# A change to a kernel

A Trainium2 kernel in Tile. Each change is traced through the code before it is run; then its result is given, and at the end why.

## The inputs

From the reference program:

~~~python
D_MODEL = 2048
BATCH = 1
SEQ = 512
DEPTH = 1
CHUNK = 64
PLE_DIM = 256
EPS = 1e-6
ATT_HEAD_DIM = 64
ATT_WIDTH = D_MODEL // 2
ATT_HEADS = ATT_WIDTH // ATT_HEAD_DIM
BAND_CHUNKS = 9
MAX_REL_DIST = 256
GLA_HEADS = 4
GLA_WIDTH = D_MODEL // 2
GLA_DV = GLA_WIDTH // GLA_HEADS
GLA_KEY_WIDTH = GLA_WIDTH // 2
GLA_DK = GLA_KEY_WIDTH // GLA_HEADS
GLA_GATE_RANK = 16
GLA_GATE_TAU = 16.0
MIX_WIDTH = ATT_WIDTH + GLA_WIDTH
IN_SPLITS = (ATT_WIDTH, ATT_WIDTH, ATT_WIDTH,
             GLA_KEY_WIDTH, GLA_KEY_WIDTH,
             GLA_WIDTH, GLA_WIDTH,
             GLA_GATE_RANK)
IN_PROJ_WIDTH = sum(IN_SPLITS)
D_FF = 5632
CONV_WIDTH = 3
kernel_name = "hybrid_chunked_attn_gla_convffn_ple"
_drawn_inputs = setup_inputs
def setup_inputs(seed: int = 0) -> dict:
    key = jax.random.key(seed)
    ks = jax.random.split(key, 20)
    f32 = jnp.float32
    def nrm(k, shape, scale):
        return jax.random.normal(k, shape, f32) * scale
    def gain(k, shape):
        return 1.0 + 0.05 * jax.random.normal(k, shape, f32)
    return {
        "x": nrm(ks[0], (BATCH, SEQ, D_MODEL), 1.0),
        "p": nrm(ks[1], (DEPTH, BATCH, SEQ, PLE_DIM), 1.0),
        "norm_mix_w": gain(ks[2], (DEPTH, D_MODEL)),
        "w_in": nrm(ks[3], (DEPTH, D_MODEL, IN_PROJ_WIDTH), D_MODEL ** -0.5),
        "att_rel_bias": nrm(ks[4], (DEPTH, ATT_HEADS, 2 * MAX_REL_DIST + 1), 0.3),
        "w_gla_gate_up": nrm(ks[5], (DEPTH, GLA_GATE_RANK, GLA_KEY_WIDTH), GLA_GATE_RANK ** -0.5),
        "b_gla_gate": nrm(ks[6], (DEPTH, GLA_KEY_WIDTH), 0.5),
        "gla_norm_w": gain(ks[7], (DEPTH, GLA_DV)),
        "w_out": nrm(ks[8], (DEPTH, MIX_WIDTH, D_MODEL), MIX_WIDTH ** -0.5),
        "norm_ffn_w": gain(ks[9], (DEPTH, D_MODEL)),
        "w_ffn_up": nrm(ks[10], (DEPTH, D_MODEL, 2 * D_FF), D_MODEL ** -0.5),
        "w_ffn_conv": nrm(ks[11], (DEPTH, CONV_WIDTH, 2 * D_FF), CONV_WIDTH ** -0.5),
        "b_ffn_conv": nrm(ks[12], (DEPTH, 2 * D_FF), 0.02),
        "w_ffn_down": nrm(ks[13], (DEPTH, D_FF, D_MODEL), D_FF ** -0.5),
        "norm_ple_w": gain(ks[14], (DEPTH, D_MODEL)),
        "w_ple_gate": nrm(ks[15], (DEPTH, D_MODEL, D_MODEL), D_MODEL ** -0.5),
        "w_ple_proj": nrm(ks[16], (DEPTH, PLE_DIM, D_MODEL), PLE_DIM ** -0.5),
        "final_norm_w": gain(ks[17], (D_MODEL,)),
    }
def setup_inputs(seed=0):
    import zlib
    import numpy as np
    out = dict(_drawn_inputs(seed))
    spreads = {}
    factors = {'gla_norm_w': 2.707, 'b_ffn_conv': 4.21, 'norm_ple_w': 21.289, 'att_rel_bias': 3.219}
    for name, (base, spread) in spreads.items():
        noise = np.random.default_rng([zlib.crc32(name.encode()), seed]).standard_normal(out[name].shape)
        drawn = base * np.exp(spread * noise) if base else spread * noise
        out[name] = __import__('jax').numpy.asarray(drawn.astype(out[name].dtype))
    for name, factor in factors.items():
        out[name] = (out[name] * factor).astype(out[name].dtype)
    return out
~~~

## The kernel

This version passes the check below. Parts that the changes do not touch are left out, as marked.

~~~python
from contextlib import ExitStack
import concourse.bass as bass
import concourse.tile as tile
from concourse import mybir
from concourse.masks import make_identity
from concourse._compat import with_exitstack
F32 = mybir.dt.float32
F32R = mybir.dt.float32r
I32 = mybir.dt.int32
AF = mybir.ActivationFunctionType
ALU = mybir.AluOpType
P = 128
T = 512
# ... lines 14 to 25 left out
PRODUCTS = {"P1": ("L11", "R11", "A"), "P2": ("L12", "R21", "B"), "P6": ("S2", "N2", "A"), "P5": ("S1", "N1", "C"),
            "P7": ("S3", "T3", "A"), "P3": ("S4", "R22", "C"), "P4": ("L22", "T4", "A"),
            "PP": ("L11", None, None)}
PRODUCT_OPERANDS = ("R11", "R21", "N2", "N1", "T3", "R22", "T4")
PLAIN = ("P1", "P2", "P6", "P5", "P7", "P3", "P4")
HALVES = ("P1", "P2", "P6", "P7", "P4", "P5", "P3")
RINGS = {"wr": ("r0", "r1", "r2")}
FRONT_RINGS = {"u": ("u0", "u1"), "c": ("c0",), "x": ("r6",)}
BACK_RINGS = {"u": ("u2", "u3", "u0", "u1"), "c": ("c1", "c2", "c0"), "x": ("x0", "x1")}
PAIR_TAGS = ("r3", "r4", "r5", "r6", "r7", "u0", "u1", "c0")
LATE = ("c1", "x0", "x1", "u2", "u3", "c2", "r8")
@with_exitstack
def encoder_block(ctx: ExitStack, tc: tile.TileContext, A, out):
    nc = tc.nc
    PSUM = bass.MemoryType.PSUM
    cp = ctx.enter_context(tc.tile_pool(name="const", bufs=1))
    tp = ctx.enter_context(tc.tile_pool(name="tmp", bufs=1))
    pg = ctx.enter_context(tc.tile_pool(name="pages", bufs=1))
    dp = ctx.enter_context(tc.tile_pool(name="dram", bufs=1, space=bass.MemoryType.DRAM))
    hp = ctx.enter_context(tc.tile_pool(name="h", bufs=1))
    pctx = ExitStack()
    pm = pctx.enter_context(tc.tile_pool(name="pm", bufs=4, space=PSUM))
    pa = pctx.enter_context(tc.tile_pool(name="pa", bufs=4, space=PSUM))
    class InOrder:
        def __init__(self, engine):
            self.engine, self.on = engine, False
        def __getattr__(self, name):
            f = getattr(self.engine, name)
            def call(*args, **kw):
                ins = f(*args, **kw)
                if self.on:
                    tc.keep_in_program_order(ins)
                return ins
            return call
    vec, act, ten = InOrder(nc.vector), InOrder(nc.scalar), InOrder(nc.tensor)
    syn, pool = InOrder(nc.sync), InOrder(nc.gpsimd)
    def in_order(on, loads=False):
        for e in (vec, act, ten):
            e.on = on
        syn.on = pool.on = loads
    ident = cp.tile([P, P], F32, name="ident")
    make_identity(nc, ident)
    ones = cp.tile([P, P], F32, name="ones")
    nc.gpsimd.memset(ones, 1.0)
    epst = cp.tile([P, 1], F32, name="epst")
# ... lines 71 to 77 stand in the diff
    rtok = cp.tile([P, TT], F32, name="rtok")
    cw = cp.tile([P, 2 * FB, 4], F32, name="cw")
    counts = {}
    rings = dict(RINGS)
    def use_rings(new):
        rings.update(new)
        for ring in new:
            counts[ring] = 0
    def page(ring, name, dt=F32, shape=(P, 1024)):
        tags = rings[ring]
        i = counts.get(ring, 0)
        counts[ring] = i + 1
        tag = tags[i % len(tags)]
        return page_pool(tag).tile(list(shape), dt, tag=tag, name=name)
    late = []
    def page_pool(tag):
        return late[0] if tag in LATE else pg
    aux = [lambda name: pa.tile([P, T], F32, tag="aux", name=name)]
    def psum_mm(name):
        return pm.tile([P, T], F32, tag="mm", name=name)
    def psum_aux(name):
        return aux[0](name)
    chores, hold = [], [1]
    def weight_pages(shift=72):
        i = counts.get("w", 0)
        counts["w"] = i + 1
        o = i % 3 * 1024 + shift
        return w_all[:, o:o + 1024], w_all[:, 3136 + o:4160 + o]
    def wtile(src, name, parts=1, between=None):
        n = src.shape[1]
        raw = page("wr", name + "_r")
        hi, lo = weight_pages()
        w = n // parts
        for i in range(parts):
            if i and between is not None:
                between()
            c = slice(i * w, (i + 1) * w)
            syn.dma_start(raw[:, c], src[:, c])
            if i == 0 and between is not None:
                vec.tensor_copy(hi[:, c], raw[:, c])
            else:
                act.activation(hi[:, c], raw[:, c], AF.Copy)
            vec.tensor_tensor(lo[:, c], raw[:, c], hi[:, c].bitcast(F32), ALU.subtract)
        for _ in range(hold[0]):
# ... lines 122 to 128 left out
    def proj(po, srcs, acts, name, order=None):
# ... lines 130 to 132 left out
        tiles = {}
        for i, kt in enumerate(order):
            h = kt // per
            if h not in tiles:
                tiles[h] = srcs[h] if isinstance(srcs[h], tuple) else wtile(srcs[h], f"{name}_{h}")
            hi, lo = tiles[h]
            o = (kt % per) * P
            mm3(po, hi[:, o:o + P], lo[:, o:o + P], acts[kt], i == 0, i == nk - 1)
    def split(dst, src):
        nc.scalar.activation(dst[:, 0, :], src, AF.Copy)
        nc.vector.tensor_tensor(dst[:, 1, :], src, dst[:, 0, :].bitcast(F32), ALU.subtract)
    def split_scaled(dst, src, col):
        nc.scalar.activation(dst[:, 0, :], src, AF.Copy, scale=col)
        nc.vector.scalar_tensor_tensor(dst[:, 1, :], src, col, dst[:, 0, :].bitcast(F32), ALU.mult, ALU.subtract)
    def sq_acc(src, first, cl=slice(0, T)):
        if first:
            act.activation(acc[:, cl], src, AF.Square)
        else:
            s = tp.tile([P, T], F32, tag="sq", name="sq")[:, cl]
            act.activation(s, src, AF.Square)
            vec.tensor_tensor(acc[:, cl], acc[:, cl], s, ALU.add)
    def rstd_tok(parts, n, dst):
        nt = parts[0].shape[1] // P
        ms = psum_aux("ms")
        for t in range(nt):
            for i, sumsq in enumerate(parts):
                ten.matmul(ms[:, t:t + 1], sumsq[:, t * P:(t + 1) * P], ones[:, 0:1],
                                 start=i == 0, stop=i == len(parts) - 1)
        w = tp.tile([P, 4 * TT], F32, tag="tok", name="tok", bufs=2)
        a, y, t = w[:, 0:nt], w[:, TT:TT + nt], w[:, 2 * TT:2 * TT + nt]
        vec.tensor_scalar(a, ms[:, 0:nt], 1.0 / n, EPS, ALU.mult, ALU.add)
        act.activation(y, a, AF.Sqrt)
        vec.reciprocal(y, y)
        vec.tensor_tensor(t, y, y, ALU.mult)
        vec.scalar_tensor_tensor(t, t, -0.5, a, ALU.mult, ALU.mult)
        vec.scalar_tensor_tensor(dst, t, 1.5, y, ALU.add, ALU.mult)
    def spread_root(pb, rt):
        for t in range(rt.shape[1]):
            ten.matmul(pb[:, t * P:(t + 1) * P], rt[:, t:t + 1].broadcast_to([P, P]), ident, start=True, stop=True)
    def rstd_bc(rt):
        nt = rt.shape[1]
        pb = psum_aux("pb")[:, :nt * P]
        spread_root(pb, rt)
        return pb
    def rstd_wide(ones_r, parts, n, dst, a):
        c = parts[0].shape[1]
        ms = psum_aux("msw")[:, :c]
        for i, q in enumerate(parts):
            ten.matmul(ms, ones_r, q, start=i == 0, stop=i == len(parts) - 1)
        act.activation(dst, ms, AF.Ln, scale=1.0 / n, bias=epst)
        t = tp.tile([P, T], F32, tag="dg", name="nwt")[:, :c]
        vec.tensor_scalar(a, ms, 1.0 / n, EPS, ALU.mult, ALU.add)
        act.activation(dst, dst, AF.Exp, scale=-0.5)
        vec.tensor_tensor(t, dst, dst, ALU.mult)
        vec.scalar_tensor_tensor(t, t, -0.5, a, ALU.mult, ALU.mult)
        vec.scalar_tensor_tensor(dst, t, 1.5, dst, ALU.add, ALU.mult)
    w_all = hp.tile([P, 6 * 1024 + 136], F32R, name="w")
    h_all = hp.tile([P, 8 * 2048], F32R, name="h1")
    def h_view(kt):
        return h_all[:, 1024 * kt:1024 * kt + 1024].rearrange("p (h t) -> p h t", h=2)
    pairs = [pg.tile([P, 2, T], F32, tag=t, name=f"pair_{t}") for t in PAIR_TAGS]
    def xslot(i, name):
        return pairs[i % 8][:, i // 8, :]
    cols = cp.tile([P, 4 * KD + 6], F32, name="cols")
    nmix, nffn, nple, nfin = (cols[:, i * KD:(i + 1) * KD] for i in range(4))
    bgate = cols[:, 4 * KD:4 * KD + 4]
    gnw = cols[:, 4 * KD + 4:4 * KD + 6]
    h1 = []
    first = xslot(0, "x0_0")
    nc.scalar.dma_start(cols, A["cols"])
# ... lines 203 to 213 stand in the diff
        h1.append(h)
        return xt
    def first_values(src, second):
        ps = [psum_mm(f"v0_{t}") for t in range(TT)]
        for kp in range(KD // 2):
            if kp == 4:
                gate_weights()
            xs = []
            if kp > 0:
                xs.append(load_input(2 * kp))
            hi, lo = wtile(src[0, kp], f"wv0_{kp}", 2 if kp < 2 else 1,
                           (lambda: xs.append(load_input(0))) if kp == 0 else None)
            xs.append(load_input(2 * kp + 1))
            sq_acc(xs[0], kp == 0)
            sq_acc(xs[1], False)
            if kp == KD // 2 - 1:
                in_order(True)
                for j in range(4):
                    value_sum_begin("S1", j)
                first_stats()
            values_page(ps, hi, lo, kp)
        next(second)
        values_out(ps, 0, [gt(f"t{t}") for t in range(TT)])
    def values_page(ps, hi, lo, kp):
        for j in range(2):
            kt = 2 * kp + j
# ... lines 240 to 246 stand in the diff
        for t in ts:
            act.activation(tiles[t], ps[t], AF.Copy, scale=rtok[:, t:t + 1])
            pool.dma_start(vgd[2 * c:2 * c + 2, :, t].rearrange("h p v -> p h v"),
                                tiles[t].rearrange("p (h v) -> p h v", h=2))
    def first_stats():
        rstd_tok([acc], D, rtok)
        gate_rank()
        act.activation(rb, rstd_bc(rtok), AF.Copy)
        gate_rank_sum()
    xa = []
    def scratch(name, shape):
        return dp.tile(list(shape), F32, name=name)
    def operand_scratch(name, kb):
        n = (min(4, kb), kb - 4)
        return {(op, g): dp.tile([P, n[g] * 256], F32, name=f"{name}_{op}{g}") for op in OPS for g in range(2)}
    def store_operand(xd, op, k, src):
        c = k % 4 * 256
        nc.sync.dma_start(xd[op, k // 4][:, c:c + 256], src)
    def store_pair(xd, k, a, b, t=None):
        t = (page("x", "tp") if t is None else t).rearrange("p (o t) -> p o t", o=4)
        a0, a1, b0, b1 = a[:, 0:256], a[:, 256:512], b[:, 0:256], b[:, 256:512]
        ops = dict(R11=a0, R21=b0, R22=b1, N1=t[:, 0, :], T3=t[:, 1, :], N2=t[:, 2, :], T4=t[:, 3, :])
        def store(*names):
            for op in names if xd else ():
                store_operand(xd, op, k, ops[op])
        store("R11", "R21", "R22")
        vec.tensor_tensor(ops["N1"], a0, a1, ALU.subtract)
        store("N1")
        vec.tensor_tensor(ops["T3"], b1, a1, ALU.subtract)
        store("T3")
        vec.scalar_tensor_tensor(ops["N2"], ops["N1"], -1.0, b1, ALU.mult, ALU.subtract)
        store("N2")
        vec.scalar_tensor_tensor(ops["T4"], ops["N2"], -1.0, b0, ALU.mult, ALU.subtract)
        store("T4")
        return ops
    H_TAGS = [(op, g) for g in range(2) for op in ("N1", "T3", "T4", "R22")]
    def xtile(op, g, name, dt=F32R):
        if (op, g) not in H_TAGS:
            return xa[0].tile([P, 2, 1024], dt, tag=f"{op}{g}", name=name)
        c = 2048 * H_TAGS.index((op, g))
        return h_all[:, c:c + 2048].rearrange("p (h n) -> p h n", h=2)
    mixd = operand_scratch("mix", 8)
# ... lines 289 to 291 left out
    def aux_bank(name):
        nbank[0] += 1
        return pp_.tile([P, T], F32, tag=aux_tags[nbank[0] % len(aux_tags)], name=name)
    class Stage:
        def __init__(self, name, units, kb, xd, weights, after, sums, edge, last=PLAIN, begin=None, begin_at=0,
# ... lines 297 to 302 left out
            n = len(units)
            how = [ends[0] or edge] * 2 + [sums] * (n - 4) + [ends[1] or edge] * 2
            self.units = [Unit(self, u, last if i >= n - 2 else PLAIN, how[i])
                          for i, u in enumerate(units)]
            for i in range(n):
                self.units[i].pos = i
            if single:
                self.groups = [[u] for u in self.units]
                return
            self.units[0].first = True
            for i in range(2):
                self.units[i].head = i
                self.units[n - 2 + i].last = i
            self.groups = [self.units[:2]] + [[u] for u in self.units[2:-2]] + [self.units[-2:]]
# ... lines 317 to 320 left out
        def load(self, op, g):
            w = self.n[g] * 256
            t = xtile(op, g, f"{self.name}_{op}{g}")
            self.x[op, g] = t
            load = nc.sync.dma_start(t[:, 1, :w].bitcast(F32), self.xd[op, g][:, :w])
            if self is wo and op == "N2":
# ... lines 327 to 330 left out
        def split_page(self, op, g):
            t = self.x[op, g] = xtile(op, g, f"{self.name}_{op}{g}")
            act.activation(t[:, 0], self.page, AF.Copy)
            vec.tensor_tensor(t[:, 1], self.page, t[:, 0].bitcast(F32), ALU.subtract)
        def split(self, op, g, body=True, tails=(0, 1)):
# ... lines 336 to 338 left out
            if body:
                act.activation(t[:, 0, :w], raw.bitcast(F32), AF.Copy)
                vec.tensor_tensor(raw, raw.bitcast(F32), t[:, 0, :w].bitcast(F32), ALU.subtract)
            if self.chained and g == 1:
                for i in tails:
                    c, src = slice(512 + 256 * i, 768 + 256 * i), self.tail[i][op]
                    act.activation(t[:, 0, c], src, AF.Copy)
# ... lines 346 to 349 left out
    class Unit:
        def __init__(self, stage, u, order, sums):
# ... lines 352 to 365 left out
            self.left = dict(A=4, B=1, C=2)
# ... lines 367 to 400 left out
    def sum_begin(unit, name):
        q = {"S1": "L21", "S3": "L21", "S2": "L11", "S4": "L12"}[name]
        sumd[unit, name] = scratch(f"{unit.stage.name}{unit.u}_{name}", (P, 1152))[:, :unit.stage.kb * P]
# ... lines 404 to 408 left out
    def sum_chores(units):
        todo = [(u, name) for u in units for name in ("S1", "S3", "S2", "S4")]
# ... lines 411 to 450 left out
    def prep_high(i, own=None):
# ... lines 452 to 459 left out
        if i + 1 < len(steps):
            nxt, p = steps[i + 1]
            q = PRODUCTS[p][0]
            if (nxt is unit or nxt.paired) and (q != "S4" or "P6" in nxt.w) and (unit, q) != (front.units[6], "S2"):
# ... lines 464 to 466 left out
        key = name
        if unit.sums != "memory":
            key = {"S4": "S2"}.get(name, "L21" if name == "S3" and unit.sums != "dma" else name)
        raw = unit.w[key]
        hi, lo = own or weight_pages(places.get(i, 24))
        act.activation(hi[:, :n], raw[:, :n], AF.Copy)
        unit.w[prod] = hi, lo
        return unit, key, hi[:, :n], lo[:, :n], raw[:, :n]
    def prep_low(p):
        if p:
            unit, key, hi, lo, raw = p
            vec.tensor_tensor(lo, raw, hi.bitcast(F32), ALU.subtract)
            used(unit, key)
    banks = [f"b{i}" for i in range(3)]
    def bank(name):
        tag = banks.pop(0)
        return tag, pp_.tile([P, T], F32, tag=tag, name=name)
    def product(unit, prod, at=None, between=None):
        if prod == "PP":
            return embedding(unit)
        _, op, b = PRODUCTS[prod]
# ... lines 488 to 492 left out
        st = unit.stage
        kb = st.kb
        for p in range(3):
            for k in range(kb):
                if p * kb + k == at:
                    between()
                x = st.piece(op, k)[:, p % 2]
# ... lines 500 to 502 left out
    def collect(unit, prod):
# ... lines 504 to 517 left out
        if quarter not in unit.have:
            unit.have.add(quarter)
            act.activation(dst, t, AF.Copy, scale=float(sign))
# ... lines 521 to 525 left out
    x_in = A["x"].rearrange("(s m) p t -> m p s t", s=2)
    streams = [x_in] + [scratch(f"x{i}d", (8, P, 2, T)) for i in (1, 3)]
    h2d, h3d = operand_scratch("h2", 8), operand_scratch("h3", 8)
    gd = [operand_scratch(f"g{i}", n // 2) for i, n in enumerate(CHUNKS)]
    x3d = scratch("x3d", (8, P, 2, T))
    def load_x(src, unit):
        unit.xs = page("c", "xs").rearrange("p (s t) -> p s t", s=2)
        load = nc.sync.dma_start(unit.xs, src[unit.u])
        if unit.stage is wo and unit.pos < 3:
# ... lines 535 to 538 left out
    def squares(unit, at, c=slice(0, T)):
        def square(s):
            if unit.first and s == 0:
                act.activation(acc[:, c], unit.xs[:, s, c], AF.Square)
            else:
                sqt[unit, s] = tp.tile([P, T], F32, tag=("sq", "dg")[s], name="sq")[:, c]
# ... lines 545 to 549 left out
        return [(at + i, j, lambda f=f, s=s: f(s)) for i, j, f, s in ((0, 2, square, 0), (1, 2, square, 1), (1, k, add, 0), (2, k, add, 1))]
    sqt = {}
    def weighted(col, unit):
        m = unit.u
        for s in range(2):
            act.activation(unit.o[:, s, :], unit.xs[:, s, :], AF.Copy, scale=col[:, m + 8 * s:m + 8 * s + 1])
    def last_quarter(nxt, col):
        def quarter(unit, name):
# ... lines 558 to 560 left out
            if name == "C11":
                t = page("x", "tp").rearrange("p (o t) -> p o t", o=4)
# ... lines 563 to 566 left out
            def scale():
                act.activation(unit.o[:, s, c], unit.xs[:, s, c], AF.Copy, scale=col[:, m + 8 * s:m + 8 * s + 1])
# ... lines 569 to 578 left out
    def after_norm(dst, xd, col):
        def after(unit):
            if unit.last is not None:
                return [(1, 0, lambda: nc.sync.dma_start(dst[unit.u], unit.xs))] + squares(unit, 6 + unit.last * 2)
            return [(0, 1, lambda: residual(dst, unit)), (1, 2, lambda: weighted(col, unit)),
                    (2, 1, lambda: store_pair(xd, unit.u, unit.o[:, 0, :], unit.o[:, 1, :]))] + squares(unit, 3 + (unit.head == 1))
# ... lines 585 to 590 left out
    held = {}
    def after_up(unit):
# ... lines 593 to 607 left out
        def join():
            ci, k, second = unit.slot
            if second:
                store_pair(gd[ci], k, held[0], unit.c[:, 1, :])
# ... lines 612 to 620 left out
    def weigh_block(u, xs, s):
        act.activation(xs[:, s, :], xs[:, s, :], AF.Copy, scale=nfin[:, u + 8 * s:u + 8 * s + 1])
# ... lines 623 to 631 left out
    stages = [Stage("wo", list(range(8)), 8, mixd, blk2(A["w_out"]), after_norm(streams[1], h2d, nffn), "s3", "dma", ends=("memory", None),
                    begin=lambda u: load_x(streams[0], u), begin_at=10, chained=True)]
    order, f0, slots = [], 0, {}
    for ci, n in enumerate(CHUNKS):
# ... lines 636 to 641 left out
    stages.append(Stage("up", order, 8, h2d, lambda f, q: A["w_up"][f + FB * (q[1] == "2"), int(q[2]) - 1], after_up,
                        "dma", "dma", ends=("memory", None), chained=True, pace=(22, 5.8), late={-FB: -1, -3: 2, -2: 6, -1: 12}))
    stages[0].quarter = last_quarter(lambda: stages[3], nffn)
    for u in stages[1].units:
        u.slot = slots[u.u]
# ... lines 647 to 653 left out
    def embedding(unit):
        hi, lo = unit.w["PP"]
        done = {}
        def multiply(i):
            pp = done[i] = psum_aux("pp")
# ... lines 659 to 661 left out
        def move(i):
            if i % 2 == 0:
                o = pg.tile([P, 1024], F32, tag="u1", name="pp_o") if (unit.u, i) == (1, 2) else page("c", "pp_o")
                done["o"] = o.rearrange("p (s t) -> p s t", s=2)
            act.activation(done["o"][:, i % 2, :], done[i], AF.Copy)
            if i % 2:
                m = 4 * unit.u + i - 1
                nc.gpsimd.dma_start(ppd[m % 8:m % 8 + 2, m // 8].rearrange("m p t -> p m t"), done["o"])
# ... lines 670 to 678 left out
        wo.split_page("N2", 0)
        move(2)
        move(3)
    def load_bias(h):
        for s in range(2):
            for r, n in ((slice(0, 64), T - CHUNK), (slice(64, P), T)):
                nc.sync.dma_start(bias[0][r, s, :n], A["bias"][h + s, r, :n])
    TILES = ((3,), (2,), (1, 0))
    att, bias = [], []
    ypair = []
    def attend(unit):
        b, M = unit.u, {}
        o = unit.o
        def tile_(name, cols, dt=F32, tag=None, bufs=1):
            return att[0].tile([P, cols], dt, tag=tag or name, name=name, bufs=bufs)
        def load_e():
            load_bias(2 * b)
        def load_v():
            M["V"] = tile_("va", T).rearrange("p (k v) -> p k v", k=TT)
            nc.sync.dma_start(M["V"], vad[b])
        def high():
            for n in ("Q", "Kh", "Kl"):
                for s in range(2):
                    M[n, s] = tile_(f"{n}{s}", T + 64, F32R)[:, 16:16 + T] if n == "Q" else tile_(f"{n}{s}", T, F32R)
            for s in range(2):
                a = slice(s * 64, s * 64 + 64)
                act.activation(M["Q", s][a], o[a, 0, :], AF.Copy, scale=0.125)
                for r in (a, slice(64 - s * 64, 128 - s * 64)):
                    act.activation(M["Kh", s][r], o[a, 1, :], AF.Copy)
        def low():
            for s in range(2):
                a, z = slice(s * 64, s * 64 + 64), slice(64 - s * 64, 128 - s * 64)
                vec.scalar_tensor_tensor(M["Q", s][z], o[a, 0, :], 0.125, M["Q", s][a].bitcast(F32), ALU.mult, ALU.subtract)
                vec.tensor_tensor(M["Kl", s][a], o[a, 1, :], M["Kh", s][a].bitcast(F32), ALU.subtract)
        def low_copy():
            for s in range(2):
                a, z = slice(s * 64, s * 64 + 64), slice(64 - s * 64, 128 - s * 64)
                act.activation(M["Kl", s][z], M["Kl", s][a].bitcast(F32), AF.Copy)
        def scores(h):
            for s in range(2):
                psc = M["psc", s, h] = psum_aux("psc")
                for i, qt in enumerate(TILES[h]):
                    w = slice(256 * i, 256 * i + max(P * (qt + 1), 256))
                    nn = w.stop - w.start
                    ql = M["Q", s][:, qt * P:(qt + 1) * P]
                    ten.matmul(psc[:, w], ql, M["Kh", s][:, :nn], start=True, stop=False)
                    ten.matmul(psc[:, w], ql, M["Kl", s][:, :nn], start=False, stop=True)
        def soft(h):
            t, at = (tile_("scb", 768) if h == 1 else tile_("sc", 1024)), 0
            for s in range(2):
                for i, qt in enumerate(TILES[h]):
                    n = P * (qt + 1)
                    sc = M["sc", s, qt] = t[:, at:at + n]
                    mx = M["mx", s, qt] = tile_("mx", 4, bufs=8)
                    at += n
                    vec.tensor_tensor_reduce(sc, M["psc", s, h][:, 256 * i:256 * i + n], bias[0][:, s, T - n:T], 1.0, -3.0e38,
                                             ALU.add, ALU.max, mx[:, 0:1])
                    vec.tensor_scalar(mx[:, 1:2], mx[:, 0:1], -1.0, None, ALU.mult)
                    act.activation(sc, sc, AF.Exp, bias=mx[:, 1:2], accum_out=mx[:, 2:3])
        def normal(h):
            for s in range(2):
                for qt in TILES[h]:
                    sc, mx = M["sc", s, qt], M["mx", s, qt]
                    vec.reciprocal(mx[:, 3:4], mx[:, 2:3])
                    vec.tensor_scalar(sc, sc, mx[:, 3:4], None, ALU.mult)
        def turn(h):
            for s in range(2):
                ptr = M["ptr", s] = psum_aux("ptr")
                for i, qt in enumerate(TILES[h]):
                    for kt in range(qt + 1):
                        ten.transpose(ptr[:, (2 * i + kt) * P:(2 * i + kt + 1) * P], M["sc", s, qt][:, kt * P:(kt + 1) * P], ident)
        def evict(h):
            n = 3 * P if h else T
            if h < 2:
                M["PTt"] = tile_("PT", 3 * T)
# ... lines 754 to 763 stand in the diff
                        ten.matmul(M["y"][s * 64:(s + 1) * 64, qt * P:(qt + 1) * P], M["V"][:, kt, s * 64:(s + 1) * 64],
                                   M["PT", h][:, s, o:o + P], start=kt == 0, stop=kt == qt)
        def result():
# ... lines 767 to 778 stand in the diff
        g = unit.u - 8
        unit.on = page("x" if g == 0 else "c", "on").rearrange("p (s t) -> p s t", s=2)
        nc.sync.dma_start(unit.on, ond[g])
    def after_gates(unit):
        g = unit.u - 8
        def times():
            vec.tensor_tensor(unit.o, unit.o, unit.on, ALU.mult)
        def pair():
            ops = store_pair(mixd if g < 2 else None, 4 + g, unit.o[:, 0, :], unit.o[:, 1, :])
            if g >= 2:
                tails[g - 2] = ops
        load = [] if g == 2 else [(0, 0, lambda: load_on(unit))]
        return load + [(0, 1, lambda: act.activation(unit.o, unit.o, AF.Silu)), (2 * (g in (1, 2)), 2, times), (2 * (g in (1, 2)), 3, pair)]
    def front_weights(u, q):
        j = ({"1": u, "2": 8 + u}[q[1]] if u < 8 else 24 + 2 * (u - 8) + (q[1] == "2") if u < 12 else
             {"1": 20, "2": 16}[q[1]] + u - 12)
        return A["w_blk"][j, int(q[2]) - 1]
    front = Stage("in", [12, 13, 14, 15] + list(range(12)), 8, None, front_weights,
                  lambda u: (attend if u.u < 8 else after_gates if u.u < 12 else linear)(u), "dma",
                  "dma", single=True, late={-4: 6, -12: 3, -11: 2, -10: 1})
    embed = Stage("pp", [0, 1, 2, 3], 8, None, lambda u, q: A["w_ple_proj"][u], lambda u: [], "dma", "dma", single=True)
    for u in embed.units:
        u.order, u.uses, u.made = ("PP",), dict(L11=1), set()
    for ci, n in enumerate(CHUNKS):
        stages.append(Stage(f"dn{ci}", list(range(8)), n // 2, gd[ci], blk2(A[f"w_dn{ci}"]),
                            after_add if ci < 2 else after_norm(streams[2], h3d, nple),
                            "dve", "dma", begin=(lambda u: load_x(streams[1], u)) if ci == 2 else None, begin_at=0, late={},
                            ends=("memory" if ci != 1 else None, "memory" if ci == 2 else None)))
    stages.append(Stage("pg", list(range(8)), 8, h3d, blk2(A["w_ple_gate"]), after_gate, "dma", "dma", last=HALVES, ends=("memory", None),
                        begin=load_gate, begin_at=9, chained=True, pace=(15, 5.3), late={-8: 1}))
    summed = [u for st in (stages[0], stages[1], stages[2], stages[5], stages[4]) for u in st.units if u.sums == "memory"]
    assert [u.stage.name for u in summed[::2]] == ["wo", "up", "dn0", "pg", "dn2", "dn2"]
    stages[4].quarter = last_quarter(lambda: stages[7], nple)
    stages[0].tail = tails
    stages[:0] = [front, embed]
    wo = stages[2]
    units = [u for st in stages for u in st.units]
    steps = []
    base = {}
    for st in stages:
        for group in st.groups:
            base[group[0]] = base[group[-1]] = len(steps)
            steps += [(u, p) for p in group[0].order for u in group]
            for u in group:
                u.paired = len(group) > 1
            need = [[(u, name) for name in (NEEDS[u.sums] if u.stage is not embed else ("L11",))] for u in group]
            wanted += [e for es in zip(*need) for e in es]
    places = {}
    def place(i):
        places[i + (1 - i) % 3] = 0
    for unit, at in ((front.units[13], 1), (front.units[14], -2)):
        place(base[unit] + at)
    plain = [i for i, (_, p) in enumerate(steps) if p == "PP"]
    for i in plain:
# ... lines 833 to 842 stand in the diff
        i0 = base[a.units[-1]]
        for n, p in enumerate(PLAIN):
            op = PRODUCTS[p][1]
            for g in range(2):
                start = 2 * n + 2 + g
                if g and b.chained:
                    start = max(start, 5)
                at = 2 * n + (11 if g else 8)
                k = 3
                if g and b.chained and op in ("R21", "T4"):
                    at, k = max(at, 15), 0 if op == "R21" else 3
                if b.chained and op == "N1":
                    at = 17 + g
                agenda[i0 + start].append((0, lambda b=b, op=op, g=g: b.load(op, g)))
                agenda[i0 + at].append((k, lambda b=b, op=op, g=g: b.split(op, g)))
    i0 = base[front.units[-1]]
    for op, loads, splits, tail in (("R11", (1, 1), ((7, 9), (8, 9)), (8, 1)), ("R21", (6, 6), ((9, 3), (9, 3)), (10, 1)),
                                    ("N2", (None, 7), (None, (10, 3)), (12, 1)), ("N1", (7, 8), ((12, 3), (13, 3)), (14, 1)),
                                    ("T3", (9, 10), ((14, 3), (15, 3)), (16, 3)), ("R22", (11, 12), ((16, 3), (17, 3)), (18, 3)),
                                    ("T4", (13, 14), ((18, 3), (19, 3)), (20, 3))):
        for g in range(2):
            if (op, g) == ("N2", 0):
                agenda[i0 + 7].append((0, lambda: wo.load_page("N2", 0, pg.tile([P, 1024], F32, tag="u0", name="wo_n2"))))
                continue
            agenda[i0 + loads[g]].append((0, lambda op=op, g=g: wo.load(op, g)))
            agenda[i0 + splits[g][0]].append((splits[g][1], lambda op=op, g=g: wo.split(op, g, True, (0,) if g else ())))
        agenda[i0 + tail[0]].append((tail[1], lambda op=op: wo.split(op, 1, False, (1,))))
    def embedding_load(raw):
        nc.sync.dma_start(raw.rearrange("p (k t) -> p k t", k=2), A["p"].rearrange("k p t -> p k t"))
        return raw
    def embedding_split(raw):
        t = xtile("N2", 0, "ps")
        ps_[:] = [t[:, 0], t[:, 1]]
        act.activation(ps_[0], raw, AF.Copy)
        vec.tensor_tensor(ps_[1], raw, ps_[0].bitcast(F32), ALU.subtract)
    raws = {}
    agenda[i0 + 2].append((0, lambda: raws.update(p=embedding_load(pg.tile([P, 1024], F32, tag="u0", name="pT")))))
    agenda[i0 + 6].append((1, lambda: embedding_split(raws["p"])))
    def attention_done():
        actx.close()
        late.append(ctx.enter_context(tc.tile_pool(name="late", bufs=1, side="right", reuse_waits="tile")))
        use_rings(BACK_RINGS)
        banks.append("b3")
        free.extend(("r6", "r7", "r8"))
        issue()
        nc.sync.dma_start(cw, A["conv"])
# ... lines 889 to 891 left out
    for i, f in enumerate(sum_chores(summed[:4])):
        agenda[11 + 5 * i].append((0, f))
    for i, f in enumerate(sum_chores(summed[4:])):
        agenda[base[stages[3].units[2]] + 10 * i].append((0, f))
    agenda[base[front.units[11]] + 7 + 12].append((5, attention_done))
    agenda[base[wo.units[0]]].append((0, more_banks))
    for st in stages:
        for group in st.groups:
            for n, u in enumerate(group):
                if st.begin:
                    wait = st.begin_at + 9 * n * (st.name == "dn0") if u.head is not None else 2 * n * (u.last is not None)
                    if st.pace and len(group) == 1:
                        wait = int(st.pace[0] + st.pace[1] * u.pos) - 5 - base[u] + base[st.units[0]]
                    if st.name == "dn0" and u.pos == 2:
                        wait = 5
                    agenda[base[u] + n + wait].append((0, lambda u=u: u.stage.begin(u)))
# ... lines 908 to 944 left out
    for n in range(2):
        u = stages[-1].units[n - 2]
        at = end + 4 + n
        agenda[at].append((1, lambda u=u: vec.tensor_tensor(u.o[:, 0, lo_half], u.o[:, 0, lo_half], rb[:, lo_half], ALU.mult)))
        agenda[at + 1].append((2, lambda u=u: act.activation(u.o[:, 0, lo_half], u.o[:, 0, lo_half], AF.Sigmoid)))
        agenda[at + 2].append((1, lambda u=u: gated(u, 0, lo_half)))
# ... lines 951 to 956 left out
    def rstd_begin(ms):
        n = ms.shape[1]
        w = tp.tile([P, 4 * TT], F32, tag="tok", name="tok", bufs=2)
# ... lines 960 to 972 left out
    def norm_step(i, by_dma):
# ... lines 974 to 979 left out
        elif i == 13 and by_dma:
            norm["all"] = tp.tile([P, T], F32, tag="dg", name="roots")
# ... lines 982 to 985 left out
        elif i == 15 and not by_dma:
            act.activation(rb, norm["pb"], AF.Copy)
        elif i == 17 and by_dma:
            act.activation(rb.rearrange("q (t p) -> q t p", t=TT), norm["all"].rearrange("q (p t) -> q t p", t=TT), AF.Copy)
# ... lines 990 to 994 left out
    VALUE_BANKS = {"P1": "A", "P2": "B", "P4": "D", "P5": "C", "P6": "A", "P3": "C", "P7": "A"}
    SUM_TAGS = ("r4", "r5", "r7", "u0")
    def value_page(name, j):
        return A["w_v_a"][int(name[1]) - 1, 4 * (int(name[2]) - 1) + j]
# ... lines 999 to 1015 left out
    def value_split(v, n):
        if n < len(v["pages"]):
            raw = v["raw"].pop(n)
            hi, lo = v["tiles"][n] = weight_pages(72 if n < 26 else 24)
            act.activation(hi, raw, AF.Copy)
# ... lines 1021 to 1032 left out
            hi, lo = v["tiles"].pop(n)
# ... lines 1034 to 1044 left out
    def values_collect(v, prod):
# ... lines 1046 to 1048 left out
        for quarter, sign, done in parts:
            c, h = int(quarter[1]) - 1, int(quarter[2]) - 1
            for i in range(2):
                dst = xslot(VALUE_SLOTS[quarter] + 8 * i, "va")
                if quarter not in v["have"]:
                    act.activation(dst, acc2[i], AF.Copy, scale=float(sign))
                else:
                    vec.tensor_tensor(dst, dst, acc2[i], ALU.add if sign > 0 else ALU.subtract)
                if done:
# ... lines 1058 to 1066 left out
    xa.append(ctx.enter_context(tc.tile_pool(name="xa", bufs=1, side="right")))
# ... lines 1068 to 1073 left out
    nc.gpsimd.affine_select(causal, causal, pattern=[[1, P]], compare_op=ALU.is_ge, fill=0, base=0, channel_multiplier=-1)
# ... lines 1075 to 1077 left out
    def gate_weights():
        nc.scalar.activation(ones_r, ones, AF.Copy)
        upr, gl = gt("t9"), gt("t10", 256)
        nc.gpsimd.memset(upr[96:P], 0.0)
        for i in range(3):
            nc.sync.dma_start(upr[32 * i:32 * i + 32], A["gate_up"])
        nc.sync.dma_start(gl, A["w_gate"])
        up2 = G["up2"] = gt("t8", T, F32R)
        nc.scalar.activation(up2, upr, AF.Copy)
# ... lines 1087 to 1091 left out
    def halves(key, make, c, src, names, k):
        if key not in held_tiles:
            held_tiles[key] = make()
        t, w = held_tiles[key], src.shape[1]
        act.activation(t[:, 0, c:c + w], src, AF.Copy)
        vec.tensor_tensor(t[:, 1, c:c + w], src, t[:, 0, c:c + w].bitcast(F32), ALU.subtract)
        for i, name in enumerate(names):
# ... lines 1099 to 1117 left out
    def gate_rank():
        plr = psum_aux("plr")
        for kt in range(KD):
            g = 32 * (kt % 4)
            ten.matmul(plr[g:g + 16], G["gl"][:, kt * 16:kt * 16 + 16], xslot(kt, ""), start=kt < 4, stop=kt >= KD - 4)
        G["plr"] = plr
    def gate_rank_sum():
        plr, lf = G["plr"], gt("S", 768)[0:16, :T]
        G["lf"] = lf
        act.activation(lf, plr[0:16], AF.Copy)
        for g in range(32, P, 32):
            vec.tensor_tensor(lf, lf, plr[g:g + 16], ALU.add)
    def gate_low():
# ... lines 1131 to 1133 left out
        act.activation(lr, rb, AF.Copy, scale=0.0)
        act.activation(lr[0:16], lf, AF.Copy)
        act.activation(lr[64:80], lf, AF.Copy)
# ... lines 1137 to 1179 left out
    def second_values(src):
        raw, tiles = {}, {}
# ... lines 1182 to 1190 left out
        def split_page(k):
            if k < KD // 2:
                hi, lo = tiles[k] = weight_pages()
                act.activation(hi, raw[k], AF.Copy)
# ... lines 1195 to 1228 left out
    def linear(unit):
# ... lines 1230 to 1232 left out
        M = {}
# ... lines 1234 to 1237 left out
        def load_v():
# ... lines 1239 to 1249 left out
        def turn():
# ... lines 1251 to 1262 left out
        def turned():
            act.activation(G["kT"], M["pkt"], AF.Copy)
        def from_start():
            vec.tensor_tensor(pairs_(eb)[:, :, 1], pairs_(eb)[:, :, 1], half(0, 0), ALU.mult)
        def updates():
            two = [psum_aux("pu") for _ in range(2)]
# ... lines 1269 to 1277 left out
        def outputs():
            M["po"] = [psum_aux("po") for _ in range(2)]
# ... lines 1280 to 1285 left out
        def out_squares():
# ... lines 1287 to 1292 left out
            M["sq"] = tp.tile([P, T], F32, tag="sq", name="osq")
            act.activation(M["s2"], M["po"][0], AF.Square)
            act.activation(M["sq"], M["po"][1], AF.Square)
            for v in range(2):
                act.activation(M["o"][v], M["po"][v], AF.Copy)
        def square_sum():
            vec.tensor_tensor(M["s2"], M["s2"], M["sq"], ALU.add)
        def square_high():
            act.activation(G["s"][:, 0], M["s2"], AF.Copy)
# ... lines 1302 to 1311 left out
        def root():
            rg = M["rg"] = tp.tile([P, T], F32, tag="sq", name="rg")
            act.activation(rg, M["ms"], AF.Ln, scale=1.0 / 256, bias=epst)
            act.activation(rg, rg, AF.Exp, scale=-0.5)
        def root_end():
            t, rg = tp.tile([P, T], F32, tag="dg", name="nwt"), M["rg"]
# ... lines 1318 to 1320 left out
        def normal(v):
# ... lines 1322 to 1326 left out
        return [(0, 0, load_v), *ahead, (2, 4, turn), (3, 1, mask), (3, 2, turned), (4, 1, from_start),
                (4, 4, updates), (5, 1, states), (5, 4, outputs), (6, 2, out_squares), (7, 1, square_sum), (7, 2, square_high),
                (8, 1, square_low), (8, 4, mean), (9, 1, root), (10, 1, root_low), (10, 1, root_end),
                (11, 1, lambda: [normal(v) for v in range(2)]), (11, 2, store)]
    def linear_pages():
        t = pg.tile([P, 2, T], F32, tag="r7", name="attn_kT")
# ... lines 1333 to 1335 left out
    va = dict(pages=[(p, j) for p in VALUE_ORDER for j in range(4)], raw={}, sum={}, tiles={}, have=set())
# ... lines 1337 to 1342 left out
    def second_out(ts):
        if not out_tiles:
            out_tiles.extend((gt("t8"), gt("t9"), gt("S", 768)[:, :T], tp.tile([P, T], F32, tag="sq", name="v_out")))
        values_out(va["first"], 1, out_tiles, ts)
    for n, *fs in ((0, (second_out, (0, 1)), (spread_differences, 4)),
# ... lines 1348 to 1353 left out
                   *((i, (value_load, va, 24 + j)) for j, i in enumerate((7, 8, 11, 12))),
# ... lines 1355 to 1360 left out
    second = second_values(A["w_v_g"])
    first_values(A["w_v_g"], second)
    for _ in second:
# ... lines 1364 to 1373 left out
    pp_ = ctx.enter_context(tc.tile_pool(name="banks", bufs=1, space=PSUM, reuse_waits="tile"))
    for t in range(4):
        pp_.tile([P, T], F32, tag=f"b{t}", name="unused")
# ... lines 1377 to 1380 left out
        att.append(actx.enter_context(tc.tile_pool(name="att", bufs=1, side="right", reuse_waits="tile")))
    def first_bias():
        bias.append(pg.tile([P, 2, T], F32, tag="r7", name="bias"))
        vec.memset(bias[0][0:64, :, T - CHUNK:T], NEG)
        load_bias(0)
    agenda[base[front.units[4]] + 9].append((0, first_bias))
    agenda[base[front.units[4]] + 12].append((0, open_attention))
    agenda[base[front.units[14]] + 5].append((0, lambda: load_on(front.units[14])))
    use_rings(FRONT_RINGS)
    for i, (unit, prod) in enumerate(steps[:-4]):
        st = unit.stage
        now[0] = i
        todo = sorted(agenda[i], key=lambda x: x[0])
# ... lines 1394 to 1396 left out
        behind = i == base[front.units[6]]
# ... lines 1398 to 1409 left out
        if st.chained and st is not wo:
            norm_step(i - base[st.units[0]], st is not stages[-1])
# ... lines 1412 to 1419 left out
        if st.chained and st is not wo and unit.head is not None and i == base[unit] + 11:
            norm_root()
        if st is stages[-1] and unit.last is not None:
            if prod == "P4" and unit is units[-2]:
                times_norm(unit, 1, lo_half)
        elif prod == unit.order[-1]:
            begin = i + 1
            if st.pace:
                begin = max(begin, base[st.units[0]] + int(st.pace[0] + st.pace[1] * unit.pos))
            if unit.pos - len(st.units) in st.late:
                begin += st.late[unit.pos - len(st.units)]
            for at, k, f in st.after(unit):
                agenda[begin + at].append((k, f))
    sums = []
    def sums_by_token(parts, ms=None, done=True):
# ... lines 1435 to 1438 left out
        for n, q in enumerate(parts):
            for t in range(2):
                ten.matmul(ms[:, t:t + 1], q[:, t * P:t * P + P], ones[:, 0:1], start=first and n == t == 0,
                           stop=done and n == len(parts) - 1, skip_group_check=True)
        return ms
    def root_begin(ms):
        w = tp.tile([P, 4 * TT], F32, tag="tok", name="tok", bufs=2)
# ... lines 1446 to 1458 left out
    def finish(c, r, ms, queue=None):
        for m in ms:
            n = len(finished)
            if n % 2 == 0:
                done_page[:] = [spare("done") if len(free) > 4 else page("u", "done")]
# ... lines 1464 to 1468 left out
    u6, u7 = units[-2:]
    x3[6], x3[7] = u6.xs, u7.xs
    def weigh_part(unit, ss, c):
        for s in ss:
            m = unit.u + 8 * s
            act.activation(unit.xs[:, s, c], unit.xs[:, s, c], AF.Copy, scale=nfin[:, m:m + 1])
    def turn(n):
# ... lines 1476 to 1481 left out
    def turned_out(n, t, r):
# ... lines 1483 to 1485 left out
        act.activation(o, t, AF.Copy, scale=r[:, n // 2:n // 2 + 1])
# ... lines 1487 to 1494 left out
    def turned_first_out(m, t, r):
        o = spare("turned")[:, :T]
        for i in range(2):
            c = slice(256 * i, 256 * i + 256)
            act.activation(o[:, c], t[:, c], AF.Copy, scale=r[:, i:i + 1])
        nc.sync.dma_start(out[0, m], o.rearrange("p (s t) -> p s t", s=2))
    lo, hi = lo_half, hi_half
    sq = lambda u, s, c: sq_page[u][:, s, c]
# ... lines 1503 to 1544 left out
    vec.tensor_tensor(sq(u7, 0, hi), u7.xs[:, 0, hi], u7.xs[:, 0, hi], ALU.mult)
    m1 = sums_by_token([acc[:, hi], sq(u6, 1, hi), sq(u7, 1, hi), sq(u6, 0, hi)], done=False)
    m1 = sums_by_token([sq(u7, 0, hi)], m1)
    turned = [turn(n) for n in range(3)]
# ... lines 1549 to 1553 left out
    turned.append(turn(3))
# ... lines 1555 to 1572 left out
def _layout(x, p, norm_mix_w, w_in, att_rel_bias, w_gla_gate_up, b_gla_gate, gla_norm_w,
# ... lines 1574 to 1596 left out
    for ci, n in enumerate(CHUNKS):
# ... lines 1598 to 1603 left out
def kernel(**inputs):
# ... lines 1605 to 1607 left out
    arrays = _layout(**{k: np.asarray(v) for k, v in inputs.items()})
    nc = bacc.Bacc("TRN2", target_bir_lowering=False, num_devices=1, dynamic_dma_scratch_size=4096)
    A = {}
    for n, a in arrays.items():
        A[n] = nc.dram_tensor("in_" + n, a.shape, mybir.dt.from_np(a.dtype), kind="ExternalInput").ap()
    out = nc.dram_tensor("out_0", (2, KD // 2, P, 2, 256), F32, kind="ExternalOutput").ap()
    with tile.TileContext(nc) as tc:
        encoder_block(tc, A, out)
    r = run_bass_kernel_spmd(nc, [{"in_" + n: a for n, a in arrays.items()}], core_ids=[0])
# ... lines 1617 to 1624 left out
    for n in range(4):
        for j in range(2):
            m, t = 2 * (n % 2) + j, n // 2
            place = h[2 * (n % 2) + t + 8 * j].reshape(P, 2, P)
            for b in range(2):
                y[m + 8 * b, :, 256 + t * P:384 + t * P] = place[:, b].T
    return np.ascontiguousarray(y.reshape(D, T).T).reshape(1, T, D)
~~~

## The check

Each version is built for the chip and then run in the instruction-level simulator with its race detector on. The run must end, and the outputs must be finite and agree with the reference within bounds. A version can fail by a data race, a semaphore race, a deadlock, NaN or inf, wrong values, a read of memory that it has not written, or a refusal by the build. The simulator fills memory that was never written with NaN and refuses most reads of bytes that still belong to an earlier tile. Tile gives a tile its slot at its first write; tiles of one tag take their slots in the order in which the code first writes them, while other ready work may be reordered; a deadlock over slots is found when the kernel is built. The race detector takes semaphore waits and drains, with what follows from them, as order. Queue order serves between TensorE's matmuls and transposes, except in the row-tile case below; on another engine it does not order a compute instruction's write after an earlier compute instruction's read, whatever the distance. It also counts as data races, when nothing orders them, two engines on one PSUM bank and 32-partition quadrant, reads included; two matmuls from different row tiles of one tiling mode into one bank and quadrant; and two Pool instructions in which different Q7 cores both read or both write the same 16 partitions, the cores being counted from each operand's start partition. A wait on an engine's compute instruction covers its earlier compute instructions. Most reads of SBUF or PSUM bytes last written under another tensor's name are refused, padding included.

## Change 1, to the kernel above

~~~diff
--- before.py
+++ after.py
@@ -71,7 +71,7 @@
     nc.gpsimd.memset(epst, EPS)
     warm = cp.tile([P, 1], F32, name="warm")
     pw = pa.tile([P, T], F32, tag="aux", name="pw")
-    for _ in range(8):
+    for _ in range(9):
         nc.tensor.matmul(pw[:, :P], ones, ones, start=True, stop=True)
     acc = cp.tile([P, T], F32, name="acc")
     rb = cp.tile([P, T], F32, name="rb")
@@ -203,11 +203,7 @@
     nc.scalar.activation(warm, ones[:, 0:1], AF.Copy)
     def load_input(kt):
         xt = xslot(kt, f"x0_{kt}") if kt else first
-        if kt == 0:
-            nc.scalar.dma_start(xt[:, :P], A["x"][kt, :, :P])
-            nc.sync.dma_start(xt[:, P:], A["x"][kt, :, P:])
-        else:
-            nc.sync.dma_start(xt, A["x"][kt])
+        nc.sync.dma_start(xt, A["x"][kt])
         h = h_view(kt)
         for c in (slice(0, P), slice(P, T)) if kt == 0 else (slice(0, T),):
             split_scaled(h[:, :, c], xt[:, c], nmix[:, kt:kt + 1])
@@ -240,7 +236,7 @@
             wh = hi[:, j * T:(j + 1) * T]
             wl = lo[:, j * T:(j + 1) * T]
             every = [(t, n) for t in range(TT) for n in range(3)]
-            for t, n in sorted(every, key=lambda e: (e[0] > 0, e[1])) if kt == 0 else every:
+            for t, n in sorted(every, key=lambda e: e[1]) if kt == 0 else every:
                 sl = slice(t * P, (t + 1) * P)
                 ten.matmul(ps[t], h1[kt][:, n // 2, sl], (wh, wl, wh)[n], start=kt == n == 0, stop=kt == KD - 1 and n == 2)
     def values_out(ps, c, tiles, ts=range(TT)):
@@ -754,10 +750,9 @@
             pt = M["PT", h] = M["PTt"][:, 768 * (h == 2):][:, :2 * n].rearrange("p (s t) -> p s t", s=2)
             for s in range(2):
                 act.activation(pt[:, s], M["ptr", s][:, :n], AF.Copy)
-        def values(h):
-            if h == 0:
-                M["y"] = pp_.tile([P, T], F32, tag="b3", name="py")
-            for i, qt in enumerate(TILES[h]):
+        def values():
+            M["y"] = pp_.tile([P, T], F32, tag="b3", name="py")
+            for h, i, qt in ((h, i, qt) for h in range(3) for i, qt in enumerate(TILES[h])):
                 for kt in range(qt + 1):
                     for s in range(2):
                         o = (2 * i + kt) * P
@@ -767,12 +762,14 @@
             if b % 2 == 0:
                 ypair[:] = [page("c", "yp").rearrange("p (s t) -> p s t", s=2)]
             act.activation(ypair[0][:, b % 2, :], M["y"], AF.Copy)
-        items = [(2, 7, load_e if b else lambda: None), (2, 2, high), (3, 1, low), (4, 2, low_copy), (5, 0, load_v), (11, 1, result)]
+        done = 14 if 2 < b < 7 else 13
+        items = [(2, 7, load_e if b else lambda: None), (2, 2, high), (3, 1, low), (4, 2, low_copy), (9, 0, load_v),
+                 (done, 4, values), (done + 1, 1, result)]
         if b % 2:
-            items.append((12, 1, lambda: store_pair(mixd, b // 2, ypair[0][:, 0, :], ypair[0][:, 1, :])))
+            items.append((done + 2, 1, lambda: store_pair(mixd, b // 2, ypair[0][:, 0, :], ypair[0][:, 1, :])))
         for h in range(3):
             items += [(t + h, k, lambda f=f, h=h: f(h)) for t, k, f in (
-                (5, 6, scores), (6, 1, soft), (7, 1, normal), (7, 5, turn), (8, 1, evict), (8 + (h == 1), 4, values))]
+                (5, 6, scores), (6, 1, soft), (7, 1, normal), (7, 5, turn), (8, 1, evict))]
         return items
     tails = [None, None]
     def load_on(unit):
@@ -833,10 +830,8 @@
         if i % 3 < 2:
             places[i] = (72, 8)[i % 3]
     for st in stages[2:]:
-        for at in (3, *range(16, 7 * len(st.units) - 14, 21)):
+        for at in (0 if st.name == "wo" else 3, *range(13 if st.name == "up" else 16, 7 * len(st.units) - 14, 21)):
             place(base[st.units[0]] + at)
-        if st.name in ("wo", "up"):
-            place(base[st.units[0]] + {"wo": 0, "up": 12}[st.name])
     agenda = [[] for _ in range(len(steps) + 60)]
     now = [0]
     for a, b in zip(stages[2:], stages[3:]):
~~~

### Trace

1. The hunks, in order.
- Warm-up: 8 becomes 9 matmuls into `pw`, columns 0:128, TensorE, PSUM tag `aux`.
- `load_input`: the kt == 0 load becomes one `nc.sync` DMA into the whole of `first`, where it was two on two queues.
- `values_page`: for kt == 0 the sort key changes from `(e[0] > 0, e[1])` to `e[1]`. This touches `ps[0..3]`, `h1[0]` and the weight pages.
- `values(h)` becomes one `values()`: one tile `py` in tag `b3`, with all reads of `M["PT", 0..2]` and `M["V"]` in one item.
- Item times: `load_v` moves from 5 to 9, values from 8/10/10 to 13 or 14, `result` from 11 to `done + 1`, and `store_pair` from 12 to `done + 2`.
- `places`: the wo set is {0, 16, 37, ...} and the up set starts at 13, where these were 3 plus 0 and 3, 16, ... plus 12.

2. Warm-up. The ninth matmul writes the same bytes from the same tile `ones`, with start and stop set. Its neighbours are the same matmul on the same engine. PSUM writes of TensorE land in issue order, as the Trainium skill states in its PSUM page. Nothing else changes.

3. Load. Does any byte of `first` go unwritten? `nc.sync.dma_start(xt, A["x"][kt])` covers columns 0:512, the union of the two former pieces. `split_scaled` still reads the two slices, and each read now waits for the one DMA. The cost is time only.

4. Order for kt == 0. Twelve pairs (t, n) sorted by n give (0,0),(1,0),(2,0),(3,0),(0,1),... `start=kt == n == 0` is true for n = 0 only, and n = 0 still comes first for each t. Each `ps[t]` is its own tile of tag `mm` (bufs=4), so it has its own bank, and a start in one bank leaves the bits of another alone. The twelve products are the same. Closed.

5. `places`. `place(i)` sets `places[i + (1 - i) % 3] = 0`, the index rounded up to 1 mod 3.
- For up, relative 12 rounded and relative 13 rounded may name the same or adjacent triples.
- The offset enters `weight_pages(places.get(i, 24))`. With o at most 2048 and shift at most 72, the high range ends at 3144 and the low range at 4160 + 2048 = 6208, inside 6280.
- `weight_pages` takes the low page from 3136 + o, and it never adds the shift there. The high page is at o + shift.
- With shift 72 the last high page is 2120:3144, which overlaps the low page 3136:4160 by 8 columns when both are live. Tile tracks that overlap as a dependency on one tile, `w_all`.
- The full effect of a moved place depends on lines 452 to 466, partly left out. No fault can be read from the printed lines.

6. The values item, block b = 0 (front.units[4]). Printed evict: `if h < 2: M["PTt"] = tile_("PT", 3 * T)`, and `tile_` has `bufs=1` with the tag equal to the name. There are three evictions:
- h = 0: tile PT#1, n = 512, view 0:1024.
- h = 1: tile PT#2, same tag, same single slot, n = 384, view 0:768.
- h = 2: no new tile, view 768:1536 of PT#2.

The three views total 2560 columns against 1536 in one tile, so PT#1 and PT#2 must share the slot in time.

7. Item times for one block: evict is (8 + h, 1), that is 8, 9 and 10. Formerly values(0) was at (8, 4), before evict(1) at (9, 1), so PT#1 had its last reader before PT#2 was written. values(1) and values(2) were both at 10, key 4, after evict(2) at (10, 1). Now `values` stands at (13, 4) and opens with h = 0, reading `M["PT", h]` of PT#1. That reader comes four steps after the first write of PT#2.

8. Can the h = 0 matmuls be moved before evict(1)? The release of PT#1 depends on all its accessors, the matmuls of `values()` included. The first write of PT#2 is `act.activation(pt[:, s], ...)` in evict(1), and it waits for that release. `in_order(True)` in `first_values` puts `act`, `ten` and `vec` in program order. No printed line turns it off before the loop, though parts are left out. On `ten`, steps 9 to 13 hold products of the main loop.

9. Those products read `hi` pages that `prep_high` writes by `act.activation(hi[:, :n], raw[:, :n], AF.Copy)`. These are issued on `act` at steps after evict(1) for the later products. The cycle is:
- evict(1) on ScalarE waits for values h = 0 on TensorE.
- values h = 0 is behind the products of steps 10 to 13 on TensorE.
- Those products wait for high splits on ScalarE.
- The high splits are behind evict(1).

A second path gives the same: turn(2) at (9, 5) and its evict(2) at (10, 1) are also behind evict(1) on ScalarE. The slot request cannot be met.

10. `M["V"]`. For b = 0 the load is at 9, before values at 13. The block for b + 1 begins 7 steps later (the `late` shifts 3, 2, 1 shorten this to 6 for the first ones), so its load is at 15 or 16 and its evict(0) at 14 or 15. The previous values are at 13, or 14 where spacing is 7. These neighbours close across blocks, which leaves the fault inside one block.

11. The last block, b = 7 (front.units[11], pos 11, no `late` entry). Its items begin at base + 7, so values lie at base + 20 and result at base + 21. `attention_done` is at `base[front.units[11]] + 7 + 12` = base + 19, and it calls `actx.close()` and opens `late`. Formerly store_pair was at base + 19 with key 1, ahead of key 5. Now `values()` reads PT and V after their pool is closed and its space given to `late`. This may be a second fault. Whether the builder refuses the late read outright or turns it into another wait is not stated.

12. `py` in `b3`. For b = 7, `banks.append("b3")` also comes one step before `py` is created. A product could take `b3` first, and then the tile would wait for its slot. This is the same kind of ordering trouble, and it is later than step 9.

13. Ranking. The PT cycle holds in every block from b = 0, given in-order engines, and slot deadlocks are found at build. The closed pool in block 7 could be refused during tracing, ahead of scheduling, so H or G keeps some weight. The forecast is a deadlock: the second PT tile waits for a reader that stands behind it.

Verdict before the run: it deadlocks (chance of passing: 3 in 100).

### Result

The version deadlocked.

~~~text
DeadlockException: Deadlock detected!
Tile s1_6050 (needed by I-6051, InstDMACopy from kernel.py::55) is waiting for a slot of tag 'r7' of pool 'pages' (bufs=1); all of that tag's slots are held by bias_2969.
Tile va_3752 (needed by I-3753, InstDMACopy from kernel.py::694) is waiting for a slot of tag 'va' (without tag= or offset=, a tile's tag is its name) of pool 'att' (bufs=1); all of that tag's slots are held by va_3416.
Tile l12_3549 (needed by I-3550, InstDMACopy from kernel.py::55) is waiting for a slot of tag 'r5' of pool 'pages' (bufs=1); all of that tag's slots are held by s1_3227.
Tile s1_3587 (needed by I-3588, InstDMACopy from kernel.py::55) is waiting for a slot of tag 'r1' of pool 'pages' (bufs=1); all of that tag's slots are held by l12_3192.
Tile s3_3699 (needed by I-3700, InstDMACopy from kernel.py::55) is waiting for a slot of tag 'r2' of pool 'pages' (bufs=1); all of that tag's slots are held by s3_3287.
Tile PT_3419 (needed by I-3420, InstActivation from kernel.py::55) is waiting for a slot of tag 'PT' (without tag= or offset=, a tile's tag is its name) of pool 'att' (bufs=1); all of that tag's slots are held by PT_3340.
Tile l22_3771 (needed by I-3772, InstDMACopy from kernel.py::55) is waiting for a slot of tag 'r0' of pool 'pages' (bufs=1); all of that tag's slots are held by s2_3468.
Tile l11_3839 (needed by I-3840, InstDMACopy from kernel.py::55) is waiting for a slot of tag 'r4' of pool 'pages' (bufs=1); all of that tag's slots are held by l11_3470.
Tile psc_3530 (needed by I-3531, InstMatmult from kernel.py::55) is waiting for a slot of tag 'b5' of pool 'banks' (bufs=1); all of that tag's slots are held by ptr_3403.
If the tiles on a line above must be live at the same time, raise bufs= for their tag or give some of them another tag.
  line 1609, in kernel: with tile.TileContext(nc) as tc:
~~~

## Trying a fix

Steps 6 to 9 found it: PT_3419 is evict(1)'s tile, PT_3340 is evict(0)'s, held for the late `values()`; the other lines likely queue behind. Two live tiles need separate storage. Step 11's `actx.close()` ahead of `values()` for b = 7 is avoided too, as a precaution.

~~~diff
--- before.py
+++ after.py
@@ -746,9 +746,13 @@
         def evict(h):
             n = 3 * P if h else T
-            if h < 2:
-                M["PTt"] = tile_("PT", 3 * T)
-            pt = M["PT", h] = M["PTt"][:, 768 * (h == 2):][:, :2 * n].rearrange("p (s t) -> p s t", s=2)
+            if h == 0:
+                pt = [tp.tile([P, T], F32, tag=tag, name="pt0") for tag in ("sq", "dg")]
+            else:
+                if h == 1:
+                    M["PTt"] = tile_("PT", 3 * T)
+                pt = [M["PTt"][:, n * (2 * h - 2 + s):n * (2 * h - 1 + s)] for s in range(2)]
+            M["PT", h] = pt
             for s in range(2):
-                act.activation(pt[:, s], M["ptr", s][:, :n], AF.Copy)
+                act.activation(pt[s], M["ptr", s][:, :n], AF.Copy)
         def values():
             M["y"] = pp_.tile([P, T], F32, tag="b3", name="py")
@@ -758,10 +762,10 @@
                         o = (2 * i + kt) * P
                         ten.matmul(M["y"][s * 64:(s + 1) * 64, qt * P:(qt + 1) * P], M["V"][:, kt, s * 64:(s + 1) * 64],
-                                   M["PT", h][:, s, o:o + P], start=kt == 0, stop=kt == qt)
+                                   M["PT", h][s][:, o:o + P], start=kt == 0, stop=kt == qt)
         def result():
             if b % 2 == 0:
                 ypair[:] = [page("c", "yp").rearrange("p (s t) -> p s t", s=2)]
             act.activation(ypair[0][:, b % 2, :], M["y"], AF.Copy)
-        done = 14 if 2 < b < 7 else 13
+        done = 10 if b == 7 else 14 if b > 2 else 13
         items = [(2, 7, load_e if b else lambda: None), (2, 2, high), (3, 1, low), (4, 2, low_copy), (9, 0, load_v),
                  (done, 4, values), (done + 1, 1, result)]
~~~

The first eviction fills `sq` and `dg`, 512 columns each, so PT holds only h = 1 and 2 and the pools do not grow. Each values item precedes the next block's evict(0). With `done` at 10, block 7 evicts, multiplies, copies and stores before `attention_done`. The risks are a left-out user of `sq` or `dg` during attention, and the moved places. Chance of passing: 77 in 100.

The patched version passed the check.

The pass bears out that keeping the h = 0 copies apart from tag `'PT'` cures the deadlock; it was not run on a chip. No order beyond the slot waits is added, and no pool grows. It gives up the later `values()` of block 7, back at 10, and in every block `sq` and `dg` are busy from evict(0) until `values()`. No run tested that `done` line alone. That no left-out line needs those tags was a guess.

## Why change 1 failed

The deciding rule, from the code and the message: a tag with `bufs=1` gives its slot to a second tile only after the last reader of the first, and a reader kept in program order cannot move up to release it. Before the change, `values(0)` at (8, 4) read the first tile ahead of evict(1) at (9, 1), and `values(1)` and `values(2)` shared the second.

On a chip. The build stops while the instructions are being ordered, so no program exists and nothing reaches a chip.

The trace in hindsight. The forecast was right; steps 7 and 8 decided it. Step 5 is false at "it never adds the shift there": `o = i % 3 * 1024 + shift` feeds both slices, so o reaches 2120, the low page starts at 3208 for shift 72, and the range ends at 6280, not 6208; among pages of shift 72 there is no 8-column overlap, since a low page at 3136:4160 needs shift 0. Step 1 is false at "the up set starts at 13": it starts at 3, then 13. Step 9 rested its product path on the partly omitted `prep_high`; the message names a wait of psc_3530 for a bank instead, likely the next block's scores, which TensorE cannot pass to reach `values()`. Its second path does not give the same through the data: what evict(2) writes is read only by the h = 2 matmuls, which come after the h = 0 matmuls in `values()`, so that data alone cannot hold back the reads that release the first PT tile. Step 8 assumed that no hidden line turns ordering off; the result agrees. The possible second fault, steps 11 and 12, was not run: the patched version has `done` 10 for the last block, so values at base + 17 precede `attention_done` at base + 19.

To carry over. When several per-part reads are gathered into one later item, list every tile each part writes by tag, and check that none needs the slot of an earlier one whose reader now comes later in a kept program order.
